# A change to a kernel

A Trainium2 kernel in Tile. Each change is traced through the code before it is run; then its result is given, and at the end why.

## The inputs

From the reference program:

~~~python
D_MODEL = 1024
BATCH = 1
SEQ = 512
DEPTH = 1
D_MIX = D_MODEL
D_RET = D_MIX // 2
D_POOL = D_MIX - D_RET
RET_HEADS = 8
RET_HEAD_DIM = D_RET // RET_HEADS
RET_CHUNK = 128
ROPE_BASE = 10000.0
POOL_WINDOWS = (2, 4, 8, 16)
POOL_GROUPS = len(POOL_WINDOWS)
POOL_GROUP_DIM = D_POOL // POOL_GROUPS
D_IN_PROJ = 4 * D_RET + D_POOL
N_EXPERTS = 32
TOP_K = 4
D_EXPERT = D_MODEL
SWIGLU_LIMIT = 7.0
SWIGLU_ALPHA = 1.702
PLE_DIM = 256
NORM_EPS = 1e-5
GN_EPS = 1e-5
CHUNK = 64
ROPE_THETA = 10000.0
RMS_EPS = 1e-6
NEG_INF = -1e30
A_HEADS = 8
A_HEAD_DIM = 64
A_WIDTH = A_HEADS * A_HEAD_DIM
IDX_HEADS = 8
IDX_DIM = 64
IDX_ROPE_DIM = 32
TOPK_MAX = 256
SPARSE_Q_BLOCK = 32
B_HEADS = 8
B_NOPE_DIM = 64
B_ROPE_DIM = 32
B_QK_DIM = B_NOPE_DIM + B_ROPE_DIM
B_V_DIM = 64
B_WIDTH = B_HEADS * B_V_DIM
Q_LORA = 384
KV_LORA = 256
DENSE_Q_BLOCK = 128
D_MIX_2 = A_WIDTH + B_WIDTH
_drawn_inputs = setup_inputs
def setup_inputs(seed=0):
    out = dict(first_inputs(seed))
    for name, value in second_inputs(seed + 1).items():
        if name != "x":
            out[name + "_2"] = value
    return out
def setup_inputs(seed=0):
    import zlib
    import numpy as np
    out = dict(_drawn_inputs(seed))
    spreads = {}
    factors = {'expert_b_gate_up': 5.548,
     'expert_b_down': 6.203,
     'norm_ple_w': 8.0,
     'norm_gain_2': 6.672,
     'a_q_norm_2': 8.0,
     'a_k_norm_2': 8.0,
     'b_q_latent_norm_2': 8.0,
     'b_kv_latent_norm_2': 8.0,
     'b_q_norm_2': 8.0,
     'b_k_norm_2': 8.0}
    for name, (base, spread) in spreads.items():
        noise = np.random.default_rng([zlib.crc32(name.encode()), seed]).standard_normal(out[name].shape)
        drawn = base * np.exp(spread * noise) if base else spread * noise
        out[name] = __import__('jax').numpy.asarray(drawn.astype(out[name].dtype))
    for name, factor in factors.items():
        out[name] = (out[name] * factor).astype(out[name].dtype)
    return out
~~~

## The kernel

This version passes the check below. Parts that the changes do not touch are left out, as marked.

~~~python
import math
from contextlib import ExitStack
import numpy as np
import concourse.bass as bass
import concourse.tile as tile
from concourse import mybir
F32 = mybir.dt.float32
F32R = mybir.dt.float32r
BF16 = mybir.dt.bfloat16
I32 = mybir.dt.int32
U32 = mybir.dt.uint32
AF = mybir.ActivationFunctionType
ALU = mybir.AluOpType
AX = mybir.AxisListType
S = 512
D = 1024
NE = 32
TOPK = 4
CAP = 96
FEW = 64
LESS = [i >= 2 and (i % 2 == 0 or i == 31) for i in range(NE)]
NT = 4
# ... lines 23 to 25 left out
BATCHES = {0: 2, 2: 2, 4: 4, 8: 8, 16: 8, 24: 8}
# ... lines 27 to 35 left out
def const_tables():
# ... lines 37 to 72 left out
    late = ("ident", "hneg", "mq", "mk")
    cols, parts, o = {}, ([], []), [0, 0]
# ... lines 75 to 85 left out
    for gi, w in enumerate((2, 4, 8, 16)):
# ... lines 87 to 95 left out
    tabs = []
    for d in (64, 32):
        half = d // 2
# ... lines 99 to 104 left out
class Kern:
# ... lines 106 to 109 left out
        self.ne = NE
# ... lines 111 to 113 left out
    def next(self, ring):
        ring.append(ring.pop(0))
        return ring[-1]
    def wchunk(self, src, k, n, dst=None, **kw):
        return self.split(self.load(src, k, n), k, n, dst, **kw)
    def load(self, src, k, n, parts=1):
        raw = self.next(self.wr).tile([128, k, n], F32, tag="wr", name="wr")
        for i in range(0, k, k // parts):
            self.nc.sync.dma_start(raw[:, i:i + k // parts], src[:, i:i + k // parts])
        return raw
    def split(self, raw, k, n, dst=None, parts=1, after=None):
        nc = self.nc
        if dst is None:
            pool = self.next(self.wh)
            dst = (pool.tile([128, k, n], F32R, tag="wh", name="wh"), pool.tile([128, k, n], F32R, tag="wl", name="wl"))
        hi, lo = dst
        if after is not None:
            nc.vector.tensor_copy(hi[:, 0, 0:1], after)
        for i in range(0, k, k // parts):
            sl = slice(i, i + k // parts)
            nc.scalar.activation(hi[:, sl], raw[:, sl], AF.Copy)
            nc.vector.tensor_tensor(out=lo[:, sl], in0=raw[:, sl], in1=hi[:, sl].bitcast(F32), op=ALU.subtract)
        return hi, lo
    def mm3(self, out, a, b, first, last):
        mm = self.nc.tensor.matmul
        mm(out, a[0], b[0], start=first, stop=False)
        mm(out, a[1], b[0], start=False, stop=False)
        mm(out, a[0], b[1], start=False, stop=last)
# ... lines 142 to 169 left out
    def transpose4(self, src, i0=0, n=4, m=128, pool=None):
        ps = (pool or self.tr).tile([128, n, m], F32, tag="tr", name="tr")
        for j in range(n):
            self.nc.tensor.transpose(ps[:, j, :], src[0:m, (i0 + j) * 128:(i0 + j + 1) * 128], self.c["ident"][0:m, 0:m])
        return ps
    def turn_in(self, src, dst, t, m=128, pool=None):
        sl = slice(t * 128, t * 128 + m)
        for j in range(2):
            self.split_in(self.transpose4(src, 4 * j, m=m, pool=pool), dst[j], sl)
    def split_in(self, ps, dst, sl):
        dh, dl = dst
        self.nc.scalar.activation(dh[:, :, sl], ps, AF.Copy)
        self.nc.vector.tensor_tensor(out=dl[:, :, sl], in0=ps, in1=dh[:, :, sl].bitcast(F32), op=ALU.subtract)
    def halves(self, pool, name):
        d = [(pool.tile([128, 4, S], F32R, tag=f"xh{j}", name=name + "h"), pool.tile([128, 4, S], F32R, tag=f"xl{j}", name=name + "l"))
# ... lines 185 to 188 left out
    def tok(self, t):
        return slice(t * 128, t * 128 + 128)
    def wsrc(self, w, k0, nk, n0, n):
        return w[k0 * 128:(k0 + nk) * 128, n0:n0 + n].rearrange("(k p) n -> p k n", p=128)
    def linear(self, w, n0, n, acts, epilogue, kt=8, by_tile=False, raw=None, then=None):
# ... lines 194 to 201 left out
        for pair in ((0, 1), (2, 3)):
            ps = {t: self.mm.tile([128, 512], F32, tag="mm", name="mm") for t in pair}
            for c0 in range(0, kt, ck):
                if c0 not in res:
                    res[c0] = self.split(raw[c0], ck, n, parts=2) if raw else self.wchunk(self.wsrc(w, c0, ck, n0, n), ck, n)
                hi, lo = res[c0]
                for t in pair:
                    for kk in range(ck):
                        k = c0 + kk
                        self.mm3(ps[t][:, 0:n], (ah[k][:, self.tok(t)], al[k][:, self.tok(t)]), (hi[:, kk, :], lo[:, kk, :]),
# ... lines 212 to 215 left out
            if then is not None:
                then()
                then = None
    def step(self):
        for f in list(self.fills):
            f[2] += f[1]
            while f[2] >= 1:
                f[2] -= 1
                if next(f[0], self) is self:
                    self.fills.remove(f)
                    break
    def fill(self, gen, rate):
        self.fills.append([gen, rate, 0.0])
        return self.fills[-1]
    def drain(self, gen=None):
        for f in list(self.fills):
            if gen is None or f[0] is gen:
                for _ in f[0]:
                    pass
                self.fills.remove(f)
    def resident(self, w, slots, **kw):
        return [[self.wchunk(self.wsrc(w, 4 * c, 4, n0, 512), 4, 512, slots[2 * i + c], **kw) for c in range(2)]
                for i, n0 in enumerate((0, 512))]
    def by_tile(self, res, acts, sl, order=(0, 1)):
        ah, al = acts
        out = []
        for half in res:
            ps = self.mm.tile([128, 512], F32, tag="mm", name="mm")
            for c in order:
                hi, lo = half[c]
                for kk in range(4):
                    k = 4 * c + kk
                    self.mm3(ps, (ah[k][:, sl], al[k][:, sl]), (hi[:, kk, :], lo[:, kk, :]),
                             c == order[0] and kk == 0, c == order[1] and kk == 3)
                self.step()
            out.append(ps)
# ... lines 252 to 254 left out
    def run(self):
        tc, nc, I = self.tc, self.nc, self.I
        with ExitStack() as g:
            self.con = g.enter_context(tc.tile_pool(name="con", bufs=1))
            self.dr = g.enter_context(tc.tile_pool(name="dr", bufs=1, space=bass.MemoryType.DRAM))
            self.h = self.con.tile([128, NT, D], F32, name="h")
            self.hn_d = self.dr.tile([S, D], F32, name="hn_d")
            self.y_d = self.dr.tile([S, D], F32, name="y_d")
            self.x2_d = self.dr.tile([S, D], F32, name="x2_d")
            wr = g.enter_context(tc.tile_pool(name="wr", bufs=2))
            wh = g.enter_context(tc.tile_pool(name="wh", bufs=2))
            with ExitStack() as a:
                wr2 = a.enter_context(tc.tile_pool(name="wr2", bufs=3))
                self.wr = [wr2, wr, wr2, wr, wr2]
                self.wh = [wh] * 2
                self.rp = a.enter_context(tc.tile_pool(name="rp", bufs=1))
                self.junk = self.rp.tile([128, D], BF16, name="junk")
                with ExitStack() as f:
# ... lines 273 to 279 stand in the diff
            with ExitStack() as f:
                self.back(f)
    def psum(self, f, name, mm, tr, **more):
        PS = bass.MemoryType.PSUM
        self.mm = f.enter_context(self.tc.tile_pool(name="mm" + name, bufs=mm, space=PS))
        self.tr = f.enter_context(self.tc.tile_pool(name="tr" + name, bufs=tr, space=PS))
    def angles(self, P):
        nc, I, c = self.nc, self.I, self.c
        pi32 = P.tile([128, NT], I32, name="pi32")
        nc.sync.dma_start(pi32, I["positions"].rearrange("b (t p) -> p (b t)", p=128))
# ... lines 290 to 299 left out
        nc.vector.tensor_tensor(out=kf, in0=kf, in1=kh, op=ALU.subtract)
        rem, parts = 2 * math.pi, []
        for _ in range(3):
            e = math.floor(math.log2(rem)) - 10
            q = math.floor(rem / 2.0 ** e) * 2.0 ** e
            parts.append(q)
            rem -= q
        parts.append(rem)
        for q in parts:
# ... lines 309 to 317 left out
    def rotate(self, o, x, cos, sin, T):
        nc = self.nc
        h, half = x.shape[1], x.shape[3]
# ... lines 321 to 323 left out
        nc.vector.tensor_tensor(out=o[:, :, 0, :], in0=o[:, :, 0, :], in1=t[:, :, 1, :], op=ALU.subtract)
        nc.vector.tensor_tensor(out=o[:, :, 1, :], in0=o[:, :, 1, :], in1=t[:, :, 0, :], op=ALU.add)
    def front(self, f):
        tc, nc, I = self.tc, self.nc, self.I
        self.psum(f, "f", 4, 4)
        P = f.enter_context(tc.tile_pool(name="fs", bufs=1))
        B8 = f.enter_context(tc.tile_pool(name="f8", bufs=4))
        A = f.enter_context(tc.tile_pool(name="fp", bufs=1))
        T2 = f.enter_context(tc.tile_pool(name="f2", bufs=2))
        T4 = f.enter_context(tc.tile_pool(name="f4", bufs=5))
# ... lines 334 to 336 left out
        ps = self.tr.tile([128, 512], F32, tag="tr", name="tr")
# ... lines 338 to 341 left out
        xs = [T4.tile([128, D], F32, tag="t4", name="xt") for _ in range(NT)]
        gain = T4.tile([128, D], F32, tag="t4", name="g_mix")
        first, last = slice(0, 512), slice(512, D)
# ... lines 345 to 358 left out
        for t in (2, 3):
            x_in(t, slice(0, D))
# ... lines 361 to 363 left out
        xd, acts = self.halves(A, "x")
        sq = P.tile([128, 2, NT], F32, name="sq")
        for half, ts in ((0, (0, 1)), (1, (0, 1)), (0, (2, 3)), (1, (2, 3))):
            o = (first, last)[half]
            for t in ts:
# ... lines 369 to 371 left out
                self.split_in(self.transpose4(x0, 4 * half), xd[half], self.tok(t))
        nc.vector.tensor_tensor(out=sq[:, 0], in0=sq[:, 0], in1=sq[:, 1], op=ALU.add)
        rn = self.rsqrt(sq[:, 0], NT, P, 1e-5, 1.0 / D)
# ... lines 375 to 381 left out
        qT = B8.tile([128, 4, S], F32, tag="b8", name="qT")
        kT = B8.tile([128, 4, S], F32, tag="b8", name="kT")
        u = self.h[:, :, 0:512]
        def rope(dst, is_k):
            def ep(t, ps):
# ... lines 387 to 391 left out
                tp = self.transpose4(flat)
                nc.scalar.activation(dst[:, :, self.tok(t)], tp, AF.Copy)
# ... lines 394 to 397 left out
        def keep(dst):
            def ep(t, ps):
                nc.scalar.activation(dst[:, t, :], ps, AF.Copy, scale=rn[:, t:t + 1])
# ... lines 401 to 405 left out
        ys = []
        def retain():
            st = {}
            for n in range(1, NT):
                ps = self.tr.tile([128, 4, 128], F32, tag="tr", name="tr")
# ... lines 411 to 420 left out
                yield
            for n in range(NT):
                tl = self.tok(n)
                sc = T4.tile([128, 2, 4, 128], F32, tag="t4", name="sc")
                pss = [self.tr.tile([128, 4, 128], F32, tag="tr", name="tr") for _ in range(2)]
                for hp in range(4):
                    for par in range(2):
                        rows = slice(64 * par, 64 * par + 64)
                        nc.tensor.matmul(pss[par][:, hp, :], kT[rows, hp, tl], qT[rows, hp, tl], start=True, stop=True)
                yield
                for par in range(2):
                    nc.vector.tensor_tensor(out=sc[:, par], in0=pss[par], in1=decay[:, par], op=ALU.mult)
                yps = self.tr.tile([128, 8, 64], F32, tag="tr", name="tr")
# ... lines 434 to 453 left out
                nc.vector.tensor_reduce(out=va, in_=sq, op=ALU.add, axis=AX.X)
# ... lines 455 to 457 left out
                ys.append(self.h[:, n, 512:1024])
                yield
        cd, cat = self.halves(A, "c")
        def pool_mix():
            band = B8.tile([128, 3, 4, 128], F32, tag="b8", name="band")
            nc.sync.dma_start(band, I["c_band"].rearrange("p (a b m) -> p a b m", a=3, b=4))
            pooled = B8.tile([128, 4, S], F32, tag="b8", name="pooled")
            for gi in range(4):
                ps = self.tr.tile([128, 4, 128], F32, tag="tr", name="tr")
                cl = self.tok(gi)
                for t in range(NT):
                    if t:
                        nc.tensor.matmul(ps[:, t, :], u[:, t - 1, cl], band[:, 2, gi, :], start=True, stop=False)
                    nc.tensor.matmul(ps[:, t, :], u[:, t, cl], band[:, 1 if t else 0, gi, :], start=(t == 0), stop=True)
                yield
                nc.scalar.activation(pooled[:, gi, :], ps.rearrange("p a b -> p (a b)"), AF.Copy)
# ... lines 474 to 478 left out
            for gi in range(4):
                ps = self.tr.tile([128, 512], F32, tag="tr", name="tr")
                nc.tensor.matmul(ps, wp[:, gi, :], pooled[:, gi, :], start=True, stop=True)
                yield
                nc.scalar.activation(ch[:, gi, :], ps, AF.Copy, scale=psc[:, gi:gi + 1])
                nc.vector.scalar_tensor_tensor(out=cl[:, gi, :], in0=ps, scalar=psc[:, gi:gi + 1], in1=ch[:, gi, :].bitcast(F32),
                                               op0=ALU.mult, op1=ALU.subtract)
        def silu(t, ps):
            gg = T2.tile([128, 512], F32, tag="v2", name="gg")
            nc.scalar.activation(gg, ps, AF.Silu, scale=rn[:, t:t + 1])
            nc.vector.tensor_tensor(out=ys[t], in0=ys[t], in1=gg, op=ALU.mult)
            self.split_in(self.transpose4(ys[t]), cd[1], self.tok(t))
# ... lines 491 to 493 left out
        nc.scalar.activation(T2.tile([128, 512], F32, tag="v2", name="early")[:, 0:1], ys[3][:, 0:1], AF.Silu)
# ... lines 495 to 497 left out
        own = [(B8.tile([128, 4, 512], F32R, tag="b8", name="woh"), B8.tile([128, 4, 512], F32R, tag="b8", name="wol")) for _ in range(2)]
# ... lines 499 to 502 left out
        R = f.enter_context(tc.tile_pool(name="fr", bufs=2))
        hT = [T4.tile([128, 8, 128], F32, tag="t4", name="hT") for _ in range(NT)]
        s2 = [[R.tile([128, 1], F32, tag=f"rs{t}{j}", name="rs", bufs=1) for j in range(2)] for t in range(NT)]
        def turned(t, half):
            o = slice(512 * half, 512 * half + 512)
            yield
            ps = self.transpose4(self.h[:, t, :], 4 * half)
            nc.scalar.activation(hT[t][:, 4 * half:4 * half + 4, :], ps, AF.Copy)
            self.sumsq(self.h[:, t, o], s2[t][half])
            yield
            if half:
                nc.scalar.dma_start(self.y_d[self.tok(t), :], self.h[:, t, :])
                yield from self.router(t, hT[t], s2[t], hg[t], R)
        hg = {}
        def gained(t, half):
            o = slice(512 * half, 512 * half + 512)
            hg[t] = hg.get(t, []) + [T2.tile([128, 512], F32, tag="rt1", name="hg")]
            nc.gpsimd.tensor_tensor(out=hg[t][half], in0=self.h[:, t, o], in1=self.rgain[:, o], op=ALU.mult)
        for t in range(NT):
            for half in range(2):
                o = slice(512 * half, 512 * half + 512)
# ... lines 524 to 528 left out
                self.fill(turned(t, half), 2.0)
        self.drain()
    def router_setup(self, T4):
        nc, I, c, C = self.nc, self.I, self.c, self.rp
        self.rgain = self.bcast_row(T4, I["norm_moe_w"], D, "g_moe", tag="t4")
# ... lines 534 to 548 left out
    def router(self, t, hT, s2, hg, T):
# ... lines 550 to 553 left out
        rs = self.rsqrt(ss, 1, T, 1e-5, 1.0 / D)
        for j in range(2):
            nc.scalar.activation(hg[j], hg[j], AF.Copy, scale=rs)
            nc.scalar.dma_start(self.hn_d[self.tok(t), 512 * j:512 * j + 512], hg[j])
        lp = self.tr.tile([128, 512], F32, tag="tr", name="tr")
        for k in range(8):
            nc.tensor.matmul(lp[:, 0:NE], hT[:, k, :], rw[:, k, :], start=(k == 0), stop=(k == 7))
        yield
# ... lines 562 to 572 left out
        gs = T.tile([128, 1], F32, tag="gs", name="gs")
        nc.scalar.activation(ge, tv[:, 0:4], AF.Exp, bias=nm, accum_out=gs)
        nc.vector.reciprocal(gs, gs)
        nc.vector.tensor_scalar(ge, ge, gs, None, op0=ALU.mult)
# ... lines 577 to 580 left out
        nc.vector.tensor_reduce(out=mk, in_=eq, op=ALU.add, axis=AX.X)
# ... lines 582 to 584 left out
        nc.vector.tensor_reduce(out=G[:, t, :], in_=eg, op=ALU.add, axis=AX.X)
        yield
        pp = self.tr.tile([128, 512], F32, tag="tr", name="tr")
        for a in range(t + 1):
            nc.tensor.matmul(pp[:, 0:NE], bf["before" if a == t else "ones"], mask[:, a, :], start=(a == 0), stop=(a == t))
# ... lines 590 to 592 left out
    def tokens(self, cols, n):
        tok = self.c["tok"].rearrange("p (a t) -> p a t", a=2)
        for t in range(NT):
            self.nc.gpsimd.tensor_copy(cols[:, t, :, 0:2], tok[:, :, t][:, None, :].to_broadcast([128, n, 2]))
    def gates(self, G, cols, n, T):
        nc = self.nc
        res = T.tile([128, NT, n], F32, tag=f"res{n}", name="res", bufs=1)
        nc.vector.tensor_copy(cols[:, :, :, 2], G)
        nc.vector.tensor_tensor(out=res, in0=G, in1=cols[:, :, :, 2], op=ALU.subtract)
        nc.vector.tensor_copy(cols[:, :, :, 3], res)
# ... lines 603 to 617 stand in the diff
                    nc.vector.tensor_scalar(oh.rearrange("p (k m) -> p k m", k=k), row, at, None, op0=ALU.is_equal)
# ... lines 619 to 624 stand in the diff
        z = T.tile([128, n], F32, tag="sz", name="sz")
        gi = T.tile([128, n], I32, tag=pre + "gi", name="gi")
        gt = T.tile([128, n], F32, tag=pre + "gt", name="gt")
        nc.vector.scalar_tensor_tensor(out=v, in0=tb[:, :, 0], scalar=16.0, in1=tb[:, :, 1], op0=ALU.mult, op1=ALU.add)
        nc.vector.tensor_scalar(z, v, 0.0, c["far"], op0=ALU.is_equal, op1=ALU.mult)
        nc.vector.scalar_tensor_tensor(out=v, in0=v, scalar=-1.0, in1=z, op0=ALU.add, op1=ALU.add)
# ... lines 631 to 637 stand in the diff
        for t in range(NT):
            nc.tensor.matmul(cp[:, 0:NE], self.bf["ones"], self.mask[:, t, :], start=(t == 0), stop=(t == NT - 1))
        key = P.tile([128, NE], F32, name="key")
        own = P.tile([128, NE], F32, name="own")
        rank = P.tile([128, 3], F32, name="rank")
        nc.vector.scalar_tensor_tensor(out=key, in0=cp[:, 0:NE], scalar=float(NE), in1=c["key"], op0=ALU.mult, op1=ALU.add)
        nc.vector.tensor_tensor(out=own, in0=key, in1=c["sel"], op=ALU.mult)
        nc.vector.tensor_reduce(out=rank[:, 0:1], in_=own, op=ALU.add, axis=AX.X)
        nc.vector.tensor_scalar(own, key, rank[:, 0:1], None, op0=ALU.is_gt)
        nc.vector.tensor_reduce(out=rank[:, 1:2], in_=own, op=ALU.add, axis=AX.X)
# ... lines 648 to 651 left out
        kp = self.tr.tile([128, 512], F32, tag="tr", name="tr")
# ... lines 653 to 660 left out
        nc.vector.tensor_tensor(out=cf[:, 0:NE], in0=cf[:, 0:NE], in1=c["caps"], op=ALU.subtract)
        nc.vector.tensor_scalar(cf[:, 0:NE], cf[:, 0:NE], 0.0, None, op0=ALU.max)
        nc.vector.tensor_reduce(out=cf[:, NE:NE + 1], in_=cf[:, 0:NE], op=ALU.max, axis=AX.X)
        self.beyond = P.tile([128, NE + 1], I32, name="beyond")
        nc.vector.tensor_copy(self.beyond, cf)
        tp = self.tr.tile([128, 512], F32, tag="tr", name="tr")
        for t in range(NT):
            nc.tensor.transpose(tp[0:64, self.tok(t)], self.by_e[:, t].rearrange("p a e -> p (a e)"), c["ident"])
        bt = T.tile([128, S], F32, tag="ag", name="by_t")[0:64]
        nc.scalar.activation(bt, tp[0:64, :], AF.Copy)
        bp = self.tr.tile([128, NT, 2, NE], F32, tag="tr", name="tr")
# ... lines 672 to 675 left out
    def moe(self, f, Q):
        tc, nc, I, c = self.tc, self.nc, self.I, self.c
        self.psum(f, "m", 3, 2)
        P = f.enter_context(tc.tile_pool(name="mp", bufs=1))
        T = f.enter_context(tc.tile_pool(name="mt", bufs=2))
# ... lines 681 to 684 left out
        bt = P.tile([128, 2 * D], F32R, name="bt")
        nc.gpsimd.memset(bt.bitcast(F32)[64:128, :], 0.0)
        ys = P.tile([128, 2, D], F32, name="ys")
        braw = ys.rearrange("p a n -> p (a n)")
        for r in (0, 32):
            nc.scalar.dma_start(braw[r:r + 32, :], I["expert_b_gate_up"][0])
        xgs = [P.tile([CAP, D], F32, name=f"xg{i}") for i in range(2)]
        for x in xgs:
            nc.gpsimd.memset(x, 0.0)
        tabs = {}
# ... lines 695 to 706 stand in the diff
                                         bounds_check=S - 1, oob_is_err=False)
        def pair(m, tag):
            t = T.tile([128, 8, 2 * m], F32R, tag=tag, name=tag)
# ... lines 710 to 719 stand in the diff
                for n in range(2):
                    bias(n, True)
            for c0 in range(0, 8, 2):
                w = raw.pop(0) if raw else self.load(src(c0 * 128, 256).rearrange("o (k p) n -> p (o k) n", p=128), 2, 1024)
                for kk in range(2):
                    k = c0 + kk
                    hi, lo = self.next(parts)
                    if raw:
                        nc.vector.tensor_copy(hi[:, 0:1], tabs[0][1])
                    nc.scalar.activation(hi, w[:, kk], AF.Copy)
                    nc.vector.tensor_tensor(out=lo, in0=w[:, kk], in1=hi.bitcast(F32), op=ALU.subtract)
                    if few:
                        for part in (hi, lo):
                            for n in range(2):
                                nc.tensor.matmul(ps[:, n, :], pair[2][:, k, :], part[:, n * 512:n * 512 + 512],
# ... lines 735 to 745 stand in the diff
                    raw = T.tile([128, 1024], F32, tag="gs", name="raw")[:, 0:512]
                    both = T.tile([128, 2, 512], F32R, tag="gs", name="both")
                    hi, lo = both[:, 0], both[:, 1]
                    nc.sync.dma_start(raw, src(k * 128, 128, n * 512, 512))
                    nc.scalar.activation(hi, raw, AF.Copy)
# ... lines 751 to 781 stand in the diff
            y = ys[0:m, self.n % 2, :]
            nc.scalar.activation(y, ps.rearrange("p a n -> p (a n)"), AF.Copy, scale=gate[0:m])
            for o in range(0, m, m // n):
                nc.gpsimd.indirect_dma_start(out=self.y_d[:, :], out_offset=bass.IndirectOffsetOnAxis(ap=rows[0:m // n], axis=0),
                                             in_=y[o:o + m // n], in_offset=None, bounds_check=S - 1, oob_is_err=False,
                                             compute_op=ALU.add)
        at = {}
        def expert(e):
            if e < 2:
                return bass.ds(e, 1)
            if e not in at:
                at[e] = nc.values_load(self.order[0:1, e:e + 1], engines=[mybir.EngineType.SP], min_val=0, max_val=NE - 1)
            return bass.ds(at[e], 1)
        def gate_up(e, half, raw=()):
            m = 128 if LESS[e] else CAP
            ps = self.mm.tile([m, 2, 512], F32, tag="mm", name="mm")
            def bias(n, first):
                r = FEW if LESS[e] else CAP
                nc.tensor.matmul(ps[0:r, n, :], sel[:, e:e + 1].to_broadcast([128, r]),
                                 bt[:, half * 1024 + n * 512:half * 1024 + n * 512 + 512], start=first, stop=False)
            ex = expert(e)
# ... lines 803 to 814 stand in the diff
            gt_d = self.dr.tile([rounds, CAP, NE], F32, name="gt_d")
            most = nc.values_load(self.beyond[0:1, NE:NE + 1], min_val=0, max_val=S)
            with tc.If(most > 0):
                for r in range(rounds):
                    for e0 in range(0, NE, 8):
                        gi, gt = self.slots(e0, 8, Q, r)
                        for d, a in ((gi_d, gi), (gt_d, gt)):
                            nc.sync.dma_start(d[r, :, e0:e0 + 8], a[0:CAP])
                with tc.For_i(0, NE, 1) as i:
                    here = nc.values_load(self.beyond[0:1, bass.ds(i, 1)], min_val=0, max_val=S)
                    es = bass.ds(nc.values_load(self.order[0:1, bass.ds(i, 1)], min_val=0, max_val=NE - 1), 1)
                    for r in range(rounds):
                        with tc.If(here > CAP * r):
                            gi = T.tile([CAP, 1], I32, tag="rgi", name="ogi")
                            gt = T.tile([CAP, 1], F32, tag="rgt", name="ogt")
                            for d, a in ((gi_d, gi), (gt_d, gt)):
                                nc.sync.dma_start(a, d[r, :, bass.ds(i, 1)])
                            x = T.tile([128, 1024], F32, tag="gs", name="ox")[0:CAP]
                            nc.gpsimd.memset(x, 0.0)
# ... lines 834 to 840 stand in the diff
                                cols = slice(half * 1024, half * 1024 + 1024)
                                pieces(lambda a, n, b, m: wgu[es, a:a + n, half * 1024 + b:half * 1024 + b + m].rearrange("o a n -> (o a) n"),
                                       ps, xp, True, True)
                                b = ys[0:CAP, 0, :]
# ... lines 845 to 878 stand in the diff
        nc.vector.tensor_tensor(out=bt[32:64, :], in0=braw[32:64, :], in1=bt[32:64, :].bitcast(F32), op=ALU.subtract)
        gather(1)
        self.arrange(P, T, sel)
# ... lines 882 to 904 stand in the diff
        self.psum(f, "b", 3, 1)
        self.st = f.enter_context(tc.tile_pool(name="stb", bufs=3, space=PS))
        self.po = f.enter_context(tc.tile_pool(name="po", bufs=1, space=PS))
        X = f.enter_context(tc.tile_pool(name="bx", bufs=1, reuse_waits="tile"))
        pt = X.tile([128, NT, 256], F32, tag="xh0", name="pt")
        nc.sync.dma_start(pt, I["p"][0, 0].rearrange("(t p) n -> p t n", p=128))
        wp = X.tile([128, 2, 1024], F32, tag="xl0", name="wp")
        nc.sync.dma_start(wp, self.wsrc(I["ple_proj_w"][0], 0, 2, 0, 1024))
        php = X.tile([128, 2, 2, S], F32R, tag="xl1", name="php")
        wph = X.tile([128, 2, 1024], F32R, tag="xh1", name="wph")
        xd, acts = self.halves(X, "x2")
        s2 = X.tile([128, NT], F32, name="s2")
        with ExitStack() as g:
            self.embed(g, xd, acts, pt, wp, wph, php, s2)
        self.attention(f, X, acts, s2)
    def embed(self, f, xd, acts, pt, wp, wph, php, s2):
        tc, nc, I, c, h = self.tc, self.nc, self.I, self.c, self.h
        B8 = f.enter_context(tc.tile_pool(name="e8", bufs=1, reuse_waits="tile"))
        T4 = f.enter_context(tc.tile_pool(name="e4", bufs=8, reuse_waits="tile"))
        T2 = f.enter_context(tc.tile_pool(name="e2", bufs=2, reuse_waits="tile"))
        self.junk = B8.tile([128, D], BF16, name="junk2")
        def inverse(x, eps, tag):
            ss = T2.tile([128, 1], F32, tag=tag, name=tag)
            self.sumsq(x, ss)
            return self.rsqrt(ss, 1, T2, eps, 1.0 / D)
        def projected(pp):
            ph, pl = php[:, 0], php[:, 1]
            flat = pt.rearrange("p t n -> p (t n)")
            for j in range(2):
                ps = self.transpose4(flat, 4 * j, pool=self.st)
                for a in range(2):
                    sl = slice(256 * j, 256 * j + 256)
                    q = ps.rearrange("p (t k) m -> p k t m", k=2)[:, a]
                    o = ph[:, a, sl].rearrange("p (t m) -> p t m", t=2)
                    nc.scalar.activation(o, q, AF.Copy)
                    nc.vector.tensor_tensor(out=pl[:, a, sl].rearrange("p (t m) -> p t m", t=2), in0=q, in1=o.bitcast(F32), op=ALU.subtract)
            lo = [T2.tile([128, D], F32R, tag="xn", name="wpl") for _ in range(2)]
            nc.scalar.activation(wph, wp, AF.Copy)
            for k in range(2):
                nc.vector.tensor_tensor(out=lo[k], in0=wp[:, k, :], in1=wph[:, k, :].bitcast(F32), op=ALU.subtract)
            for t in range(NT):
                sl = self.tok(t)
                for n in range(2):
                    nn = slice(512 * n, 512 * n + 512)
                    ps = self.mm.tile([128, 512], F32, tag="mm", name="mm")
                    for k in range(2):
                        self.mm3(ps, (ph[:, k, sl], pl[:, k, sl]), (wph[:, k, nn], lo[k][:, nn]), k == 0, k == 1)
                    self.evac(pp[:, t, nn], ps)
        def routed(t):
            y = T4.tile([128, D], F32, tag="t4", name="y")
            nc.sync.dma_start(y, self.y_d[self.tok(t), :])
            return y
        def gather(t, y):
# ... lines 958 to 960 left out
            self.turn_in(y, xd, t, pool=self.st)
            rs[t] = inverse(ht, 1e-5, "ss")
        def gated(t, halves=(0, 1)):
            ht = h[:, t, :]
            for half in halves:
                o = slice(512 * half, 512 * half + 512)
# ... lines 967 to 971 left out
        def normed(t):
            ht = h[:, t, :]
            xn = T2.tile([128, D], F32, tag="xn", name="xn")
            nc.vector.tensor_tensor(out=xn, in0=ht, in1=g2, op=ALU.mult)
            self.turn_in(xn, xd, t, pool=self.st)
# ... lines 977 to 982 left out
        pp = B8.tile([128, NT, D], F32, name="pp")
        first = routed(0)
        gp = self.bcast_row(B8, I["norm_ple_w"], D, "g_ple")
# ... lines 986 to 988 left out
        res = self.resident(I["ple_gate_w"][0], [None, None] + own, parts=2, after=php[:, 1, 1, S - 1:S].bitcast(F32))
        gather(1, routed(1))
        gf = self.bcast_row(B8, I["final_norm_w"], D, "g_fin")
        g2 = self.bcast_row(B8, I["norm_gain_2"], D, "g_2")
# ... lines 993 to 997 left out
        for half in range(2):
# ... lines 999 to 1002 left out
    def attention(self, f, X, acts, s2):
        tc, nc, I, c = self.tc, self.nc, self.I, self.c
        P = f.enter_context(tc.tile_pool(name="bp", bufs=1, reuse_waits="tile"))
        slots = [f.enter_context(tc.tile_pool(name=f"b8{i}", bufs=1, reuse_waits="tile")) for i in range(7)]
        T2 = f.enter_context(tc.tile_pool(name="b2", bufs=2, reuse_waits="tile"))
        def big(slot, shape, name, dt=F32):
            return slots[slot].tile(shape, dt, tag="b8", name=name)
# ... lines 1010 to 1024 left out
        def gained(g, tabs, half, name):
            out = []
            for i, tab in enumerate(tabs):
# ... lines 1028 to 1031 left out
                out.append(o)
# ... lines 1033 to 1036 left out
        def turn_rope(o, x, tabs, t):
            o, x = (a.rearrange("p h (s d) -> p h s d", s=2) for a in (o, x))
            self.rotate(o, x, *(a[:, t, None].to_broadcast(list(x.shape)) for a in tabs), T2)
        w = I["w_in_2"][0]
        qiT = big(0, [128, 4, S], "qiT")
        kiT = P.tile([128, S], F32, name="kiT")
        wi = P.tile([128, NT, 8], F32, name="wi")
        def held(t, ps, n):
            x = T2.tile([128, 512], F32, tag="ev", name="ev", bufs=3)
            nc.scalar.activation(x[:, 0:n], ps[:, 0:n], AF.Copy, scale=1.0 if t is None else s2[:, t:t + 1])
            return x
        def ep_qi(t, ps):
# ... lines 1049 to 1051 left out
            nc.scalar.activation(o[:, :, 32:64], p3[:, :, 32:64], AF.Copy)
            turn_rope(o[:, :, 0:32], p3[:, :, 0:32], r32, t)
            tp = self.transpose4(o.rearrange("p h d -> p (h d)"))
            nc.scalar.activation(qiT[:, :, self.tok(t)], tp, AF.Copy)
# ... lines 1056 to 1058 left out
        def latent(x, n, gain, dh, dl, t):
# ... lines 1060 to 1065 left out
            tp = self.transpose4(o, 0, n // 128)
            nc.scalar.activation(dh[:, :, self.tok(t)], tp, AF.Copy)
            nc.vector.tensor_tensor(out=dl[:, :, self.tok(t)], in0=tp, in1=dh[:, :, self.tok(t)].bitcast(F32), op=ALU.subtract)
        def ep_ki(t, ps):
# ... lines 1070 to 1075 left out
            tp = self.transpose4(o.rearrange("p a d -> p (a d)"), 0, 1)
# ... lines 1077 to 1094 left out
                    ps = self.st.tile([128, 512], F32, tag="tr", name="tr")
# ... lines 1096 to 1120 left out
        def stream(tiles):
# ... lines 1122 to 1131 left out
                    scores[g] = ps = self.st.tile([128, 512], F32, tag="tr", name="tr")
# ... lines 1133 to 1135 left out
            for g, ((i, hs, _, v, vcol, out), grp, first, last) in enumerate(groups):
# ... lines 1137 to 1151 left out
                tp = self.transpose4(e, 0, nb, pool=self.st)
# ... lines 1153 to 1202 left out
        def dense(hf, qbT, kbT):
            def score(dst, hd, i, nk):
                nc.tensor.matmul(dst, qbT[0:100, hd, self.tok(i)], kbT[0:100, hd, 0:nk], start=True, stop=True)
            lo = 512 + 256 * hf
            return stream([(i, range(4), score, vb, lambda hd: slice(256 * hf + 64 * hd, 256 * hf + 64 * hd + 64),
                            om[:, i, lo:lo + 256]) for i in range(NT)])
        def ep_a(dst, tabs):
            def ep(t, ps):
# ... lines 1211 to 1221 left out
                tp = self.transpose4(o.rearrange("p h d -> p (h d)"))
# ... lines 1223 to 1291 left out
        ps = self.tr.tile([128, 4, 128], F32, tag="tr", name="tr")
# ... lines 1293 to 1300 left out
def kernel(**inputs):
# ... lines 1302 to 1304 left out
    tables, cols = const_tables()
# ... lines 1306 to 1314 left out
~~~

## The check

Each version is built for the chip and then run in the instruction-level simulator with its race detector on. The run must end, and the outputs must be finite and agree with the reference within bounds. A version can fail by a data race, a semaphore race, a deadlock, NaN or inf, wrong values, a read of memory that it has not written, or a refusal by the build. The simulator fills memory that was never written with NaN and refuses most reads of bytes that still belong to an earlier tile. Tile gives a tile its slot at its first write; tiles of one tag take their slots in the order in which the code first writes them, while other ready work may be reordered; a deadlock over slots is found when the kernel is built.

## Change 1, to the kernel above

~~~diff
--- before.py
+++ after.py
@@ -273,7 +273,7 @@
                     self.front(f)
                 with ExitStack() as f:
                     Q = f.enter_context(tc.tile_pool(name="mq", bufs=2, reuse_waits="tile"))
-                    more = [f.enter_context(tc.tile_pool(name=f"wr4{i}", bufs=1, reuse_waits="tile")) for i in range(5)]
+                    more = [f.enter_context(tc.tile_pool(name=f"wr4{i}", bufs=1, reuse_waits="tile")) for i in range(2)]
                     self.wr = [wr, wr2, wr, wr2, wr2] + more
                     self.moe(f, Q)
                 self.wr, self.wh = [wr], [wh]
@@ -603,15 +603,18 @@
         nc.vector.tensor_tensor(out=res, in0=res, in1=cols[:, :, :, 3], op=ALU.subtract)
         nc.vector.tensor_copy(cols[:, :, :, 4], res)
     def slots(self, i0, n, T, late=None):
+        for t3 in self.slots_by(i0, n, T, self.tr.tile([128, 512], F32, tag="tr", name="tr"), late):
+            pass
+        return t3
+    def slots_by(self, i0, n, T, ps, late=None):
         nc, c = self.nc, self.c
         pre = "m" if late is None else "o"
         by, cols = (self.by_e, self.tcols0) if i0 == 0 and late is None else (self.by_i, self.tcols)
-        ps = self.tr.tile([128, 512], F32, tag="tr", name="tr")
         for j in range(n):
             i = i0 + j
             for t in range(NT):
                 at = by[:, t, 0, i:i + 1]
-                oh = T.tile([128, 128], BF16, tag="oh", name="oh", bufs=6)
+                oh = T.tile([128, 128], BF16, tag="oh", name="oh", bufs=10)
                 if late is None:
                     k = 2 if LESS[i] else 1
                     row = self.bf["iota"][:, None, 0:128 // k].to_broadcast([128, k, 128 // k])
@@ -619,6 +622,7 @@
                 else:
                     nc.vector.tensor_scalar(oh, c["iota"], float((FEW if LESS[i] else CAP) + CAP * late), at, op0=ALU.add, op1=ALU.is_equal)
                 nc.tensor.matmul(ps[:, j * 5:j * 5 + 5], oh, cols[:, t, i, :], start=(t == 0), stop=(t == NT - 1))
+            yield
         tb = T.tile([128, n, 5], F32, tag="tb", name="tb")
         nc.vector.tensor_copy(tb, ps[:, 0:n * 5].rearrange("p (e c) -> p e c", c=5))
         v = T.tile([128, n], F32, tag="sv", name="sv")
@@ -631,7 +635,7 @@
         nc.vector.tensor_copy(gi, v)
         nc.vector.tensor_tensor(out=gt, in0=tb[:, :, 2], in1=tb[:, :, 3], op=ALU.add)
         nc.vector.tensor_tensor(out=gt, in0=gt, in1=tb[:, :, 4], op=ALU.add)
-        return gi, gt
+        yield gi, gt
     def arrange(self, P, T, sel):
         nc, c = self.nc, self.c
         cp = self.tr.tile([128, 512], F32, tag="tr", name="tr")
@@ -695,12 +699,27 @@
         X = {}
         halves = [[self.wh[0].tile([128, 2, 1024], F32R, tag=tag, name=tag) for tag in ("wh", "wl")] for _ in range(2)]
         parts = [[a[:, i] for a in pair] for i in range(2) for pair in halves]
+        parts += [[P.tile([128, 1024], F32R, name=f"w{k}{i}") for k in "hl"] for i in range(2)]
+        self.at_tile, self.late = 0, []
+        def later(stages):
+            self.late += [(self.at_tile + d, fn) for d, fn in stages]
+        def now(stages):
+            for _, fn in stages:
+                fn()
+        def next_tile(n=1):
+            self.at_tile += n
+            while due := [a for a in self.late if a[0] <= self.at_tile]:
+                a = min(due, key=lambda a: a[0])
+                self.late.remove(a)
+                a[1]()
+        def tables(e, t3):
+            for j in range(BATCHES[e]):
+                tabs[e + j] = [a[:, j:j + 1] for a in t3]
+        def table(e):
+            ps = self.mm.tile([128, 2, 512], F32, tag="mm", name="mm")
+            gen = self.slots_by(e, BATCHES[e], Q, ps[:, 0, :])
+            later([(j, lambda: next(gen)) for j in range(BATCHES[e])] + [(BATCHES[e] + 2, lambda: tables(e, next(gen)))])
         def gather(e):
-            if e in BATCHES:
-                n = BATCHES[e]
-                t3 = self.slots(e, n, Q)
-                for j in range(n):
-                    tabs[e + j] = [a[:, j:j + 1] for a in t3]
             m = FEW if LESS[e] else CAP
             nc.gpsimd.indirect_dma_start(out=xgs[e % 2][0:m], out_offset=None, in_=self.hn_d[:, :],
                                          in_offset=bass.IndirectOffsetOnAxis(ap=tabs[e][0][0:m], axis=0),
@@ -710,10 +729,15 @@
             return t[:, :, 0:m], t[:, :, m:2 * m], t
         def turned(x, m):
             p = pair(m, "x2")
-            self.turn_in(x, [(p[0][:, 4 * j:4 * j + 4], p[1][:, 4 * j:4 * j + 4]) for j in range(2)], 0, m)
-            return p
+            tp = {}
+            def begin(j):
+                tp[j] = self.transpose4(x, 4 * j, m=m)
+            def end(j):
+                self.split_in(tp[j], [a[:, 4 * j:4 * j + 4] for a in p[0:2]], slice(0, m))
+            return p, [(1, lambda: begin(0)), (3, lambda: begin(1)), (4, lambda: end(0)), (6, lambda: end(1))]
         def turn(e):
-            X[e] = turned(xgs[e % 2], FEW if LESS[e] else CAP)
+            X[e], stages = turned(xgs[e % 2], FEW if LESS[e] else CAP)
+            return stages
         A = {}
         def chunks(src, ps, pair, raw=(), bias=None, few=False):
             if bias is not None and not few:
@@ -735,11 +759,12 @@
                                                  start=k == 0 and part is hi, stop=k == 7 and part is lo)
                                 if bias is not None and k == 0 and part is hi:
                                     bias(n, False)
-                        continue
-                    for n in range(2):
-                        nn = slice(n * 512, n * 512 + 512)
-                        self.mm3(ps[:, n, :], (pair[0][:, k, :], pair[1][:, k, :]), (hi[:, nn], lo[:, nn]),
-                                 bias is None and k == 0, k == 7)
+                    else:
+                        for n in range(2):
+                            nn = slice(n * 512, n * 512 + 512)
+                            self.mm3(ps[:, n, :], (pair[0][:, k, :], pair[1][:, k, :]), (hi[:, nn], lo[:, nn]),
+                                     bias is None and k == 0, k == 7)
+                    next_tile()
         def pieces(src, ps, pair, first, last):
             for k in range(8):
                 for n in range(2):
@@ -751,31 +776,34 @@
                     nc.vector.tensor_tensor(out=lo, in0=raw, in1=hi.bitcast(F32), op=ALU.subtract)
                     self.mm3(ps[:, n, :], (pair[0][:, k, :], pair[1][:, k, :]), (hi, lo), first and k == 0, last and k == 7)
         wgu, wdn = I["expert_w_gate_up"][0], I["expert_w_down"][0]
+        def glu(gt, up):
+            def clamp(g, u):
+                nc.vector.tensor_scalar(gt, g, 7.0, None, op0=ALU.min)
+                nc.vector.tensor_scalar(up, u, 7.0, -7.0, op0=ALU.min, op1=ALU.max)
+            return (clamp, lambda: nc.scalar.activation(gt, gt, AF.Gelu_apprx_sigmoid),
+                    lambda: nc.vector.scalar_tensor_tensor(out=up, in0=up, scalar=1.0, in1=gt, op0=ALU.add, op1=ALU.mult))
         def clamped(ps, half, p):
             gu = ps.rearrange("p a (m s) -> p (a m) s", s=2)
-            gt = T.tile([CAP, 512], F32, tag="ag", name="ag")
-            up = T.tile([CAP, 512], F32, tag="au", name="au")
-            nc.vector.tensor_scalar(gt, gu[:, :, 0], 7.0, None, op0=ALU.min)
-            nc.vector.tensor_scalar(up, gu[:, :, 1], 7.0, -7.0, op0=ALU.min, op1=ALU.max)
-            nc.scalar.activation(gt, gt, AF.Gelu_apprx_sigmoid)
-            nc.vector.scalar_tensor_tensor(out=up, in0=up, scalar=1.0, in1=gt, op0=ALU.add, op1=ALU.mult)
-            o = slice(4 * half, 4 * half + 4)
-            self.split_in(self.transpose4(up, m=CAP), [a[:, o] for a in p[0:2]], slice(0, CAP))
+            gt, up = (T.tile([CAP, 512], F32, tag=tag, name=tag) for tag in ("ag", "au"))
+            clamp, gelu, mul = glu(gt, up)
+            tp = []
+            return [(3, lambda: clamp(gu[:, :, 0], gu[:, :, 1])), (5, gelu), (6, mul),
+                    (7, lambda: tp.append(self.transpose4(up, m=CAP))),
+                    (10, lambda: self.split_in(tp[0], [a[:, 4 * half:4 * half + 4] for a in p[0:2]], slice(0, CAP)))]
         def folded(ps, half, p):
             gs = T.tile([128, 2, 512], F32, tag="gs", name="gs")
-            nc.scalar.activation(gs, ps, AF.Copy)
             v = gs.rearrange("p a (m s) -> p (a m) s", s=2)
-            tp = self.tr.tile([128, 8, FEW], F32, tag="tr", name="tr")
-            for s in range(2):
-                for b in range(4):
-                    nc.tensor.matmul(tp[:, 4 * s + b, :], v[:, b * 128:b * 128 + 128, s], c["fold"], start=True, stop=True)
-            gt = T.tile([128, 4, FEW], F32, tag="ag", name="ag")
-            up = T.tile([128, 4, FEW], F32, tag="au", name="au")
-            nc.vector.tensor_scalar(gt, tp[:, 0:4], 7.0, None, op0=ALU.min)
-            nc.vector.tensor_scalar(up, tp[:, 4:8], 7.0, -7.0, op0=ALU.min, op1=ALU.max)
-            nc.scalar.activation(gt, gt, AF.Gelu_apprx_sigmoid)
-            nc.vector.scalar_tensor_tensor(out=up, in0=up, scalar=1.0, in1=gt, op0=ALU.add, op1=ALU.mult)
-            self.split_in(up, [a[:, 4 * half:4 * half + 4] for a in p[0:2]], slice(0, FEW))
+            gt, up = (T.tile([128, 4, FEW], F32, tag=tag, name=tag) for tag in ("ag", "au"))
+            clamp, gelu, mul = glu(gt, up)
+            tp = []
+            def fold():
+                tp.append(self.tr.tile([128, 8, FEW], F32, tag="tr", name="tr"))
+                for s in range(2):
+                    for b in range(4):
+                        nc.tensor.matmul(tp[0][:, 4 * s + b, :], v[:, b * 128:b * 128 + 128, s], c["fold"], start=True, stop=True)
+            return [(3, lambda: nc.scalar.activation(gs, ps, AF.Copy)), (4, fold), (6, lambda: clamp(tp[0][:, 0:4], tp[0][:, 4:8])),
+                    (7, gelu), (8, mul),
+                    (9, lambda: self.split_in(up, [a[:, 4 * half:4 * half + 4] for a in p[0:2]], slice(0, FEW)))]
         def scatter(ps, gate, rows, n=1):
             self.n += 1
             m = ps.shape[0]
@@ -803,12 +831,12 @@
             chunks(lambda r, n: wgu[ex, r:r + n, half * 1024:half * 1024 + 1024], ps, X[e], raw, bias, LESS[e])
             if half == 0:
                 A[e] = pair(FEW if LESS[e] else CAP, "a2")
-            (folded if LESS[e] else clamped)(ps, half, A[e])
+            later((folded if LESS[e] else clamped)(ps, half, A[e]))
         def down(e):
             ps = self.mm.tile([128 if LESS[e] else CAP, 2, 512], F32, tag="mm", name="mm")
             ex = expert(e)
             chunks(lambda r, n: wdn[ex, r:r + n, :], ps, A[e], few=LESS[e])
-            scatter(ps, tabs[e][1], tabs[e][0], 2 if LESS[e] else 1)
+            later([(3, lambda: scatter(ps, tabs[e][1], tabs[e][0], 2 if LESS[e] else 1))])
         def overflow():
             rounds = -(-(S - FEW) // CAP)
             gi_d = self.dr.tile([rounds, CAP, NE], I32, name="gi_d")
@@ -834,7 +862,8 @@
                             nc.gpsimd.indirect_dma_start(out=x, out_offset=None, in_=self.hn_d[:, :],
                                                          in_offset=bass.IndirectOffsetOnAxis(ap=gi[:, 0:1], axis=0),
                                                          bounds_check=S - 1, oob_is_err=False)
-                            xp = turned(x, CAP)
+                            xp, stages = turned(x, CAP)
+                            now(stages)
                             ap = pair(CAP, "a2")
                             for half in range(2):
                                 ps = self.mm.tile([CAP, 2, 512], F32, tag="mm", name="mm")
@@ -845,34 +874,37 @@
                                 row = I["expert_b_gate_up"][0, es, cols]
                                 nc.sync.dma_start(b, row.to_broadcast([CAP, 1024]))
                                 nc.vector.tensor_tensor(out=b, in0=ps.rearrange("p a n -> p (a n)"), in1=b, op=ALU.add)
-                                clamped(b.rearrange("p (a n) -> p a n", a=2), half, ap)
+                                now(clamped(b.rearrange("p (a n) -> p a n", a=2), half, ap))
                             ps = self.mm.tile([CAP, 2, 512], F32, tag="mm", name="mm")
                             pieces(lambda a, n, b, m: wdn[es, a:a + n, b:b + m].rearrange("o a n -> (o a) n"), ps, ap, True, True)
                             scatter(ps, gt, gi)
         def gated_bias():
-            bd = ys[:, 0, :]
+            bd = T.tile([128, D], F32, tag="gs", name="bd")
             for r in range(0, 128, NE):
                 nc.sync.dma_start(bd[r:r + NE], I["expert_b_down"][0])
-            g4 = T.tile([128, NT, 4, NE], F32, tag="gs", name="g4")
+            g4 = T.tile([128, NT, 4, NE], F32, tag="ag", name="g4")
             nc.vector.tensor_copy(g4, self.G[:, :, None, :].to_broadcast([128, NT, 4, NE]))
-            gT = T.tile([128, S], F32R, tag="au", name="gT")
-            bs = T.tile([128, D], F32R, tag="gs", name="bs")
+            gT = P.tile([128, S], F32R, name="gT")
+            bs = P.tile([128, D], F32R, name="bs")
             tp = self.tr.tile([128, 512], F32, tag="tr", name="tr")
             for t in range(NT):
                 nc.tensor.transpose(tp[:, self.tok(t)], g4[:, t].rearrange("p a e -> p (a e)"), c["ident"])
-            nc.scalar.activation(gT, tp, AF.Copy)
-            for r in (32, 96):
-                q = slice(r, r + NE)
-                nc.vector.tensor_tensor(out=gT[q], in0=tp[q], in1=gT[q].bitcast(F32), op=ALU.subtract)
-            nc.scalar.activation(bs, bd, AF.Copy)
-            nc.vector.tensor_tensor(out=bs[64:128], in0=bd[64:128], in1=bs[64:128].bitcast(F32), op=ALU.subtract)
-            for t in range(NT):
+            def parts():
+                nc.scalar.activation(gT, tp, AF.Copy)
+                for r in (32, 96):
+                    q = slice(r, r + NE)
+                    nc.vector.tensor_tensor(out=gT[q], in0=tp[q], in1=gT[q].bitcast(F32), op=ALU.subtract)
+                nc.scalar.activation(bs, bd, AF.Copy)
+                nc.vector.tensor_tensor(out=bs[64:128], in0=bd[64:128], in1=bs[64:128].bitcast(F32), op=ALU.subtract)
+            def products(t):
                 ps = self.mm.tile([128, 2, 512], F32, tag="mm", name="mm")
                 for n in range(2):
                     nc.tensor.matmul(ps[:, n, :], gT[:, self.tok(t)], bs[:, n * 512:n * 512 + 512], start=True, stop=True)
-                nc.scalar.activation(self.h[:, t, :], ps.rearrange("p a n -> p (a n)"), AF.Copy)
+                later([(3, lambda: nc.scalar.activation(self.h[:, t, :], ps.rearrange("p a n -> p (a n)"), AF.Copy))])
+            later([(3, parts)] + [(4 + 8 * t, lambda t=t: products(t)) for t in range(NT)])
         ne = self.ne
         self.gates(self.G[:, :, 0:2], self.tcols0, 2, T)
+        tables(0, self.slots(0, BATCHES[0], Q))
         gather(0)
         nc.vector.tensor_copy(bt[0:64, 0:1], tabs[0][1][0:64])
         nc.scalar.activation(bt[0:64, :], braw[0:64, :], AF.Copy)
@@ -882,23 +914,28 @@
         def early(i, dst):
             nc.sync.dma_start(dst, self.wsrc(wgu[i // 8], 2 * (i % 4), 2, 1024 * (i // 4 % 2), 1024))
             return dst
-        raws = [early(i + i // 8, self.next(self.wr).tile([128, 2, 1024], F32, tag="wr", name="wr")) for i in range(10)]
-        raws += [early(11 + i, self.h[:, 2 * i:2 * i + 2, :]) for i in range(2)]
+        raws = [early(i, self.next(self.wr).tile([128, 2, 1024], F32, tag="wr", name="wr")) for i in range(7)]
+        raws += [early(7 + i, self.h[:, 2 * i:2 * i + 2, :]) for i in range(2)]
         overflow()
-        raws.insert(8, early(8, ys))
-        turn(0)
+        raws.append(early(9, ys))
+        now(turn(0))
         for e in range(ne):
+            if e == 0:
+                table(2)
             gate_up(e, 0, raws)
             if e + 2 < ne:
                 gather(e + 2)
             if e:
                 down(e - 1)
             if e + 1 < ne:
-                turn(e + 1)
+                later(turn(e + 1))
+            if e + 3 in BATCHES:
+                table(e + 3)
             gate_up(e, 1, raws)
-            if e == min(12, ne - 1):
+            if e == min(10, ne - 1):
                 gated_bias()
         down(ne - 1)
+        next_tile(8)
     def back(self, f):
         tc, nc, I, c = self.tc, self.nc, self.I, self.c
         PS = bass.MemoryType.PSUM
~~~

### Trace

1. Diff inventory.
- `more`: five to two `wr4` pools; ring `self.wr` has 7 entries.
- `slots` becomes a wrapper over generator `slots_by(ps)`; tag `oh` bufs 6 to 10; a `yield` per j and a last `yield gi, gt`.
- `parts` gains two pairs of P tiles `wh0, wl0, wh1, wl1`; counter `self.at_tile`, list `self.late`, helpers `later`, `now`, `next_tile`, `tables`, `table`.
- `gather` no longer makes tables; `table(e)` uses one `mm` tile of two banks.
- `turned`/`turn` return stages (1, 3, 4, 6), tag `tr`.
- `chunks`: `next_tile()` after each k.
- `clamped`/`folded` return stages, the last at +10 and +9; tags ag, au, gs, tr.
- `gate_up`, `down` put stages in `later`; scatter at +3.
- Overflow runs its stages with `now`.
- `gated_bias`: bd in gs, g4 in ag, gT and bs in P; stages 3 and 4+8t.
- Early loads: 7 in the ring, 2 in h, 1 in ys; main loop rearranged; `next_tile(8)` after `down(ne - 1)`.

2. Space. Removed: three slots of 2·1024·4 = 8192 B, 24576 B. Added: four of 4096 = 16384, gT 2048, bs 4096, oh 4·256 = 1024, together 23552 B. The sum falls by 1024 B.

3. Generator count. For n entries there are n `next` calls that stop at the bare `yield`, and one more that gives `(gi, gt)`. `table` queues exactly `BATCHES[e]` plus one. `slots` returns the last value, the pair. `gen` and `e` belong to one call of `table`, so the lambdas bind correctly.

4. Are tables ready before `gather`? Batch 2: queued at tile 0, set at 4; `gather(2)` is at tile 8. Batch 4: e=1, queued at 32, set at 38; `gather(4)` at 48. Batch 8: queued at T, set at T+10; `gather(8)` at T+16. The same holds for 16 and 24. All come in time.

5. The `mm` tag, 3 slots. At tile 32: down(0)'s ps lives to 35, gate_up(1,1)'s to 43, the table's from 33 to 38. The next first write is at 40, with down(0)'s slot free. With a batch of 8, the table's tile ends at T+10, gate_up(6,0) opens at T+8, and the ps before the previous one ended at T+3: three live. The bias products open at R+4+8t and close at +7 through e=11 and 12, while table(16) begins in e=13. No overlap exceeds three.

6. Tags `mgi`/`mgt` in Q have two slots. Batch 4's gi is written at tile 38 while batch 0's is read by scatter(1) at 59. Can that lock? down(1) needs A[1] and weights, none of which depend on batch 4; gather(4) and its turn do, and the turn comes in e=3. Ready work may be reordered past the waiting copy, so no cycle is visible.

7. The `tr` tag, 2 slots. In e=1: the clamped tile opens at rel 15, closes at 18; turn opens at 17 and 19, closes at 20 and 22. At 19 the clamped one is already read. In e=0: 9–12, 11–14, 15–18. The bias `tp` opens at R and is read at R+3, before fold opens its tile at R+4. At most two.

8. Early loads. Seven ring entries are two wr, three wr2 and two more, all different. Chunks 7 and 8 are in h, 9 in ys; the list is popped 0..9, so gate_up(1,0) gets 8 and 9 and then loads. ys is read at tiles 18–20, before scatter(0) at 35. h is overwritten only from e=10 on. Order closes by the counter.

9. Gathers: xgs[1] is read by turn(1) at tiles 9 and 11, rewritten by gather(3) at 24. Closed. bd in gs: written at R, read at R+3; folded(10,1) opens its gs at R+3, a second slot.

10. Now A[e] against down(e). The first trip, e=0: half 1 is queued at tile 16, `self.split_in` at 26. down(0) runs from 24; k=4 is traced with the counter at 28. The columns 4..7 are written first. For a LESS expert: queued at R, split at R+9; gate_up(e+1,0) takes R..R+8, down(e) starts at R+8, and k=4 is at R+12. Good, thanks to the gate_up in between.

11. Last trip, e=31, LESS[31] is True. After `gate_up(e, 1, raws)` comes `later(folded(...))` at counter R: stages R+3, R+4, R+6, R+7, R+8, R+9. The loop ends, and `down(ne - 1)` follows at once, with no gate_up between them and nothing advancing the counter. In `down(31)`, k goes 0..7, each followed by `next_tile()`. The matmul for k=4 is traced at counter R+4 and reads `pair[2][:, k, :]` of A[31]. Columns 4..7 of that tile are written only by `split_in(up, [a[:, 4 * half:4 * half + 4] ...])` with half 1, at R+9, inside the final `next_tile(8)`.

12. Could half 1 have reached A[31] otherwise? `A[e] = pair(FEW..., "a2")` is a fresh tile at half 0, and half 0's split (rel 17) fills only columns 0..3. Could the tracker order the later write before the read? Dependencies follow the traced order, so the late split waits on the matmuls as write after read. The k=4..7 matmuls thus read bytes that A[31] has not written; under tag a2 they belong to an earlier expert's activations. This is independent of the schedule.

13. The final flush: `next_tile(8)` reaches R+16, past scatter at R+11, so nothing is left queued; that closes the tail but not the read above.

14. Weighing. Slots and space close, so the build is expected to complete; the batch-4 gi wait (step 6) is the remaining deadlock risk and is only possible. The certain fault is in the last expert's down projection: A[31]'s second half is read before it is written. The simulator should refuse this read of another tile's bytes before any output is compared. Forecast: the failure is a read of unwritten or stale memory.

Verdict before the run: it reads memory that it has not written, or goes out of bounds (chance of passing: 4 in 100).

### Result

The version read memory that it had not written, or went out of bounds.

~~~text
RuntimeError: Attempt to read data for sbuf tensor a2_15236 (id: 2285) accessed memory that's potentially conflicting with
  - a2_14724 (line 728, 
~~~

## Trying a fix

Step 11 found this fault. In the message, which is cut, a2_15236 fits A[31], and a2_14724, made at line 728 in `pair`, is the slot's earlier tile. The fix runs the due stages before `down(ne - 1)`; other `down` calls have eight tiles in between.

~~~diff
--- before.py
+++ after.py
@@ -935,4 +935,5 @@
             if e == min(10, ne - 1):
                 gated_bias()
+        next_tile(10)
         down(ne - 1)
         next_tile(8)
~~~

With the counter moved to R+10, all six stages of `folded(31, 1)`, the last due at R+9, are traced before the first matmul of `down(31)`, so both halves of A[31] are written. The scatter is then due at R+21 and the final `next_tile(8)` reaches R+26. No tile is added and the order of first writes in each tag stays. The outputs were never compared, so wrong values elsewhere remain the main risk, a small one. Chance of passing: 88 in 100.

The patched version passed the check.

The run confirms that the patched version passes; it was not run on a chip. The patch is a cure: A[31]'s second half is written before it is read. It gives up the tracing of `down(31)`'s k=0..7 before and between the deferred stages of `folded(31, 1)`, although k=0..3 did not need the second half. Since 31 is in `LESS`, `next_tile(9)` would also reach the split. The other printed `down` call needs no mending.

## Why change 1 failed

A read depends on the writes traced before it; a write traced later waits for that read and cannot supply its data. That most reads of bytes that still belong to an earlier tile are refused is the checker's stated rule; the order comes from the code.

In the starting kernel `folded` ran to its `split_in` inside `gate_up`, so both halves of A[e] were written before `down(e)`. On a chip (not run) the matmuls would use old activations for half of the inner columns of the last trip's expert and give wrong values.

The trace in hindsight. Steps 10 to 12 decided it. Recounted and right: the space change (24576 against 23552 B), the table times 4, 38 and T+10, scatter(1) at 59, the `tr` spans, and in the failing version the tail at R+16 past R+11.

Step 6 left a doubt over the two `mgi` slots. The failing version got past the build, and the patched version keeps those lines and passes, so no deadlock lay there. The change's moves of the early chunks, closed in step 8, also stand in the patched version.

To carry over. When a change defers a producer by a count of later work items, recount the last trip, where the work that separates producer and consumer in other trips may be absent, and compare the traced position of the first dependent read with the due count.
